# Two-layer trunk of differential, grouped-query and memory attention with gating

A Trainium2 kernel in Tile, and a series of changes to it. Each change is traced through the code, then its result is given.

For each of two layers the kernel projects normalised, transposed activations by weight chunks of 256 columns, each weight and activation split into a high and a low F32R part and multiplied in three terms by `mm3`. Rotated queries and keys go to DRAM scratch, values stay in SBUF as float16 pairs, and gates go to `g_scr`. The attention work is cut into `load`, `mx`, `unit`, `pv` and `fin` events, which `lay` gives times; they are sorted with the remaining projection steps and traced in that order. Pools with a fixed number of slots per tag hold the tiles, the PSUM pools `ps_e`, `ps_a` and `ps_b` having two slots each, and the framework derives the semaphores from tracked reads and writes and gives a slot back after the last reader. The layer ends with the output projection, whose weights lie in the `wo`, `wp` and `op` pools, followed by the post norm and the residual add.

## The inputs

The reference program's inputs, by name, type and shape:

~~~text
x: float32 [1, 1024, 1024]
mem: float32 [1, 256, 1024]
pre_norm: float32 [2, 1024]
w_in: float32 [2, 1024, 3072]
diff_lambda: float32 [2, 4, 32]
diff_subln: float32 [2, 64]
gqa_q_norm: float32 [2, 64]
gqa_k_norm: float32 [2, 64]
mem_norm: float32 [2, 1024]
w_mem_kv: float32 [2, 1024, 512]
w_out: float32 [2, 1024, 1024]
post_norm: float32 [2, 1024]
~~~

## The kernel

This version passes the check below.

~~~python
import math
from contextlib import ExitStack
import numpy as np
import concourse.bass as bass
import concourse.tile as tile
from concourse import bass_isa, mybir
from concourse.masks import make_identity
from concourse._compat import with_exitstack
F32 = mybir.dt.float32
F32R = mybir.dt.float32r
F16 = mybir.dt.float16
AF = mybir.ActivationFunctionType
ALU = mybir.AluOpType
AX = mybir.AxisListType
PSUM = bass.MemoryType.PSUM
DRAM = bass.MemoryType.DRAM
P = 128
D = 1024
S = 1024
NT = S // P
KT = D // P
DEPTH = 2
HD = 64
NM = 256
EPS = 1e-6
LN_TOP = 8.0 * math.log(2.0)
DQ, DK, DV, DG, GQ, GK, GV, GG, MQ, MG = 0, 384, 768, 1152, 1536, 1920, 2048, 2176, 2560, 2816
CHUNKS = {
    "dq0": ((DQ, 256),),
    "dq1": ((DQ + 256, 128), (GK, 128)),
    "dk0": ((DK, 256),),
    "dk1": ((DK + 256, 128), (GV, 128)),
    "dv0": ((DV, 256),),
    "dv1": ((DV + 256, 128), (MQ, 128)),
    "dg0": ((DG, 256),),
    "dg1": ((DG + 256, 128), (MG, 128)),
    "gq0": ((GQ, 256),),
    "gq1": ((GQ + 256, 128), (MQ + 128, 128)),
    "gg0": ((GG, 256),),
    "gg1": ((GG + 256, 128), (MG + 128, 128)),
}
FIRST = ("dq0", "dk0", "dv0")
REST = ("dg0", "dq1", "dk1", "dv1", "dg1", "gq0", "gq1", "gg0", "gg1")
NC = 256
W_BUFS = 14
WO_KEEP = 14
W_POOL = 4
E_BUFS = 6
PV_LAG = 2.3
FIN_LAG = 0.7
LO_DVE = (0, 4)
HI_ACT = (16, 16)
def raw(t):
    return t.bitcast(F32)
@with_exitstack
def trunk(ctx, tc, t_in, t_out):
    nc = tc.nc
    act, dve, pool, pe = nc.scalar, nc.vector, nc.gpsimd, nc.tensor
    x_d = t_in["x"].rearrange("b s d -> (b s) d")
    mem_d = t_in["mem"].rearrange("b s d -> (b s) d")
    out_d = t_out.rearrange("b s d -> (b s) d")
    const = ctx.enter_context(tc.tile_pool(name="const", bufs=1))
    dram = ctx.enter_context(tc.tile_pool(name="scr", bufs=1, space=DRAM))
    small = ctx.enter_context(tc.tile_pool(name="small", bufs=4))
    wr = ctx.enter_context(tc.tile_pool(name="wr", bufs=3))
    wp = ctx.enter_context(tc.tile_pool(name="wp", bufs=W_BUFS))
    big = ctx.enter_context(tc.tile_pool(name="big", bufs=16))
    ps_e = ctx.enter_context(tc.tile_pool(name="ps_e", bufs=2, space=PSUM))
    ps_a = ctx.enter_context(tc.tile_pool(name="ps_a", bufs=2, space=PSUM))
    ps_b = ctx.enter_context(tc.tile_pool(name="ps_b", bufs=2, space=PSUM))
    def open_pool(name, bufs=1, side=None):
        cm = tc.tile_pool(name=name, bufs=bufs, side=side, reuse_waits="tile")
        return cm, cm.__enter__()
    def close_pool(cm):
        cm.__exit__(None, None, None)
    ident = const.tile([P, P], F32, name="ident")
    make_identity(nc, ident)
    mhalf = const.tile([P, 8], F32, name="mhalf")
    dve.memset(mhalf, -0.5)
    lin = const.tile([P, 2, NT, 16], F32, name="lin")
    nc.sync.dma_start(out=lin, in_=t_in["lin_tab"])
    axt = const.tile([P, 2, NT, HD], F32, name="axt")
    nc.sync.dma_start(out=axt, in_=t_in["ax_tab"])
    wcount = [0]
    def load_piece(src, j, cols, p=None, tag="wt"):
        rt = wr.tile([P, 2, NC], F32, name="rt")
        off = 0
        for c0, n in cols:
            nc.sync.dma_start(
                out=rt[:, :, off:off + n],
                in_=src[j * 2 * P:(j + 1) * 2 * P, c0:c0 + n].rearrange("(a p) n -> p a n", p=P))
            off += n
        hi = (p or wp).tile([P, 2, NC], F32R, name=tag)
        lo = (p or wp).tile([P, 2, NC], F32R, name=tag if tag == "wt" else tag + "l")
        act.activation(hi, rt, AF.Copy)
        lo_eng = pool if wcount[0] % 16 < W_POOL else dve
        wcount[0] += 1
        lo_eng.tensor_sub(out=lo, in0=rt, in1=raw(hi))
        return hi, lo, rt
    def load_w(src, cols):
        return [load_piece(src, j, cols) for j in range(KT // 2)]
    def mm3(ps, lhi, llo, w):
        n = 0
        for kt in range(KT):
            hi, lo, _ = w[kt // 2]
            for a, b in ((lhi, hi), (lhi, lo), (llo, hi)):
                pe.matmul(ps, lhsT=a[:, kt, :], rhs=b[:, kt % 2, :], start=(n == 0), stop=(n == 3 * KT - 1))
                n += 1
    def rstd_of(ss, n, inv):
        u = small.tile([P, 8], F32, name="u")
        dve.tensor_scalar(out=u[:, :n], in0=ss, scalar1=inv, scalar2=EPS, op0=ALU.mult, op1=ALU.add)
        r = small.tile([P, 8], F32, name="r")
        pool.tensor_tensor(out=r[:, :n], in0=u[:, :n], in1=mhalf[:, :n], op=ALU.pow)
        return r
    def split_T(src, hi, lo, pp, tag):
        for h in range(2):
            ps = pp.tile([P, 512], F32, name=tag)
            for j in range(4):
                b = 4 * h + j
                pe.transpose(out=ps[:, j * P:(j + 1) * P], in_=src(b), identity=ident)
            v = ps.rearrange("p (b t) -> p b t", t=P)
            act.activation(hi[:, 4 * h:4 * h + 4, :], v, AF.Copy)
            dve.tensor_sub(out=lo[:, 4 * h:4 * h + 4, :], in0=v, in1=raw(hi)[:, 4 * h:4 * h + 4, :])
    def norm_T(xt, gbc, hn, hi, lo, pp, tag):
        ss = small.tile([P, 1], F32, name="ss")
        act.activation(hi.rearrange("p a b -> p (a b)"), xt, AF.Square, accum_out=ss)
        r = rstd_of(ss, 1, 1.0 / D)
        dve.scalar_tensor_tensor(out=hn, in0=xt, scalar=r[:, 0:1], in1=gbc, op0=ALU.mult, op1=ALU.mult)
        split_T(lambda b: hn[:, b * P:(b + 1) * P], hi, lo, pp, tag)
    def new_big():
        return big.tile([P, S], F32R, name="big")
    def new_xT():
        return [tuple(new_big().rearrange("p (k t) -> p k t", t=P) for _ in range(2)) for _ in range(NT)]
    def gain_max(gbc):
        g = const.tile([P, 1], F32, name="gmx", bufs=3)
        dve.tensor_reduce(out=g, in_=gbc, axis=AX.X, op=ALU.max, apply_absolute_value=True)
        return g
    def vscale(gmx, w, c0, c1):
        gm = small.tile([P, 8], F32, name="gm")
        for j, (_, _, rt) in enumerate(w):
            dve.tensor_reduce(out=gm[:, 1 + j:2 + j], in_=rt[:, :, c0:c1], axis=AX.XY, op=ALU.max,
                              apply_absolute_value=True)
        wm = small.tile([P, 2], F32, name="wm")
        dve.tensor_reduce(out=wm[:, 0:1], in_=gm[:, 1:5], axis=AX.X, op=ALU.max)
        pool.partition_all_reduce(out_ap=wm[:, 1:2], in_ap=wm[:, 0:1], channels=P,
                                  reduce_op=bass_isa.ReduceOp.max)
        c = const.tile([P, 4], F32, name="vc", bufs=6)
        dve.tensor_tensor(out=c[:, 2:3], in0=gmx, in1=wm[:, 1:2], op=ALU.mult)
        dve.tensor_scalar(out=c[:, 2:3], in0=c[:, 2:3], scalar1=1e-30, scalar2=0.0625, op0=ALU.max, op1=ALU.mult)
        dve.reciprocal(out=c[:, 0:1], in_=c[:, 2:3])
        dve.tensor_scalar(out=c[:, 1:2], in0=c[:, 2:3], scalar1=0.5, scalar2=None, op0=ALU.mult)
        return c
    def put_v(vt, ps, c, n):
        v = ps.rearrange("p (h d) -> p h d", d=HD)
        act.activation(vt[:, :, n, 0:HD], v, AF.Identity, scale=c[:, 0:1])
        dve.scalar_tensor_tensor(out=vt[:, :, n, 66:130], in0=v, scalar=c[:, 0:1], in1=vt[:, :, n, 0:HD],
                                 op0=ALU.mult, op1=ALU.subtract)
    x_scr = dram.tile([S, D], F32, name="x_scr")
    y_scr = dram.tile([P, NT, D], F32, name="y_scr")
    g_scr = dram.tile([P, 16, NT, HD], F32, name="g_scr")
    def scr2(name, nb, n=S):
        return [dram.tile([P, nb, n], F32, name=f"{name}{i}") for i in range(2)]
    scr = {"dq0": scr2("s_dqa", 2), "dq1": scr2("s_dqb", 2), "dk0": scr2("s_dka", 2), "dk1": scr2("s_dkb", 1),
           "gq0": scr2("s_gqa", 2), "gq1": scr2("s_gqb", 2), "dv1": scr2("s_mqa", 1), "mk": scr2("s_mka", 2, NM)}
    ones_d = dram.tile([2, S], F32, name="ones_d")
    xT = new_xT()
    w_next = None
    for l in range(DEPTH):
        lam0 = 0.8 - 0.6 * math.exp(-0.3 * l)
        w_in = t_in["w_in"][l]
        v_cm, vp = open_pool(f"v{l}", side="right")
        vd = vp.tile([P, 6, NT, 130], F16, name="vd")
        vg = vp.tile([P, 2, NT, 130], F16, name="vg")
        vm = vp.tile([P, 4, 2, 130], F16, name="vm")
        sc = {}
        for t in (vd, vg, vm):
            pool.memset(t[:, :, :, 64:66], 1.0)
        if l == 0:
            st_cm, stp = open_pool("start", bufs=3, side="right")
            gbc = stp.tile([P, D], F32, name="gbc", bufs=1)
            nc.sync.dma_start(out=gbc, in_=t_in["pre_norm"][l].partition_broadcast(P))
            gmx = gain_max(gbc)
            on = stp.tile([2, S], F32, name="on", bufs=1)
            dve.memset(on, 1.0)
            onr = stp.tile([2, S], F32R, name="onr", bufs=1)
            dve.tensor_copy(out=onr, in_=on)
            nc.sync.dma_start(out=ones_d, in_=raw(onr))
            for t in range(NT):
                xt = stp.tile([P, D], F32, name="xt")
                nc.sync.dma_start(out=xt, in_=x_d[t * P:(t + 1) * P, :])
                if t == 0:
                    w_next = load_w(w_in, CHUNKS[FIRST[0]])
                norm_T(xt, gbc, xt, xT[t][0], xT[t][1], ps_b, "pb")
            close_pool(st_cm)
        pj_cm, pj = open_pool(f"pj{l}", side="left")
        gains = {}
        for nm, key in (("q", "gqa_q_norm"), ("k", "gqa_k_norm")):
            g1 = pj.tile([P, HD], F32, name="gain" + nm)
            nc.sync.dma_start(out=g1, in_=t_in[key][l].partition_broadcast(P))
            gains[nm] = g1
        sub1 = pj.tile([P, HD], F32, name="sub1")
        nc.sync.dma_start(out=sub1, in_=t_in["diff_subln"][l].partition_broadcast(P))
        dve.tensor_scalar(out=sub1, in0=sub1, scalar1=0.5 * (1.0 - lam0), scalar2=None, op0=ALU.mult)
        def rope_out(nat, a, b, n):
            av = a.rearrange("p (g h d) -> p g h d", h=2, d=16)
            bv = b.rearrange("p (g h d) -> p g h d", h=2, d=16)
            nv = nat.rearrange("p (g h d) -> p g h d", h=2, d=16)
            dve.tensor_tensor(out=nv[:, :, 0, :], in0=av[:, :, 0, :], in1=bv[:, :, 1, :], op=ALU.subtract)
            dve.tensor_tensor(out=nv[:, :, 1, :], in0=av[:, :, 1, :], in1=bv[:, :, 0, :], op=ALU.add)
        def rope_lin(nat, ps, t, n):
            a = pj.tile([P, NC], F32, name="ra")
            b = pj.tile([P, NC], F32, name="rb")
            for i, o in ((0, a), (1, b)):
                dve.tensor_tensor(out=o[:, :n].rearrange("p (g d) -> p g d", d=16),
                                  in0=ps.rearrange("p (g d) -> p g d", d=16),
                                  in1=lin[:, i, t:t + 1, :].broadcast_to([P, n // 16, 16]), op=ALU.mult)
            rope_out(nat, a[:, :n], b[:, :n], n)
        def rope_ax(nat, ps, t, nh, gain):
            n = nh * HD
            sq = pj.tile([P, NC], F32, name="sq")
            xg = nat
            act.activation(sq[:, :n], ps, AF.Square)
            dve.tensor_tensor(out=xg[:, :n].rearrange("p (h d) -> p h d", d=HD),
                              in0=ps.rearrange("p (h d) -> p h d", d=HD),
                              in1=gain.unsqueeze(1).broadcast_to([P, nh, HD]), op=ALU.mult)
            ss = small.tile([P, 8], F32, name="ss8")
            dve.tensor_reduce(out=ss[:, :nh], in_=sq[:, :n].rearrange("p (h d) -> p h d", d=HD),
                              axis=AX.X, op=ALU.add)
            r = rstd_of(ss[:, :nh], nh, 1.0 / HD)
            def v3(x):
                return x[:, :n].rearrange("p (h d) -> p h d", d=HD)
            dve.tensor_tensor(out=v3(xg), in0=v3(xg), in1=r[:, :nh].unsqueeze(2).broadcast_to([P, nh, HD]),
                              op=ALU.mult)
            a = pj.tile([P, NC], F32, name="ra")
            b = pj.tile([P, NC], F32, name="rb")
            for i, o in ((0, a), (1, b)):
                dve.tensor_tensor(out=v3(o), in0=v3(xg), in1=axt[:, i, t:t + 1, :].broadcast_to([P, nh, HD]),
                                  op=ALU.mult)
            rope_out(nat, a[:, :n], b[:, :n], n)
        def put_T(nat, nb, sp, t):
            ps = ps_b.tile([P, 512], F32, name="pb")
            for j in range(nb):
                pe.transpose(out=ps[:, j * P:(j + 1) * P], in_=nat[:, j * P:(j + 1) * P], identity=ident)
            hi = pj.tile([P, 2, P], F32R, name="sh")
            lo = pj.tile([P, 2, P], F32R, name="sl")
            v = ps.rearrange("p (b t) -> p b t", t=P)[:, :nb, :]
            act.activation(hi[:, :nb, :], v, AF.Copy)
            dve.tensor_sub(out=lo[:, :nb, :], in0=v, in1=raw(hi)[:, :nb, :])
            nc.sync.dma_start(out=sp[0][:, :nb, t * P:(t + 1) * P], in_=raw(hi)[:, :nb, :])
            nc.sync.dma_start(out=sp[1][:, :nb, t * P:(t + 1) * P], in_=raw(lo)[:, :nb, :])
        gst = {}
        def put_gate(ps, t, c):
            th = pj.tile([P, NC], F32, name="sq")
            act.activation(th, ps, AF.Tanh, scale=0.5)
            if t % 2 == 0:
                gst[c] = pj.tile([P, 4, 2, HD], F32, name="gs")
            g = gst[c]
            dve.scalar_tensor_tensor(out=g[:, :, t % 2, :], in0=th.rearrange("p (h d) -> p h d", d=HD), scalar=1.0,
                                     in1=ps.rearrange("p (h d) -> p h d", d=HD), op0=ALU.add, op1=ALU.mult)
            nd = {"dg0": 4, "dg1": 2}.get(c, 0)
            if nd:
                pool.tensor_tensor(out=g[:, 0:nd, t % 2, :], in0=g[:, 0:nd, t % 2, :],
                                   in1=sub1.unsqueeze(1).broadcast_to([P, nd, HD]), op=ALU.mult)
            if t % 2 == 1:
                for h0, a, b in {"dg0": ((0, 0, 4),), "dg1": ((4, 0, 2), (12, 2, 4)),
                                 "gg0": ((6, 0, 4),), "gg1": ((10, 0, 2), (14, 2, 4))}[c]:
                    nc.sync.dma_start(out=g_scr[:, h0:h0 + b - a, t - 1:t + 1, :], in_=g[:, a:b])
        pend = []
        def flush():
            while pend:
                pend.pop(0)()
        def step(c, t, w):
            if c in FIRST:
                ps = ps_e.tile([P, D], F32, name="pe")[:, 0:NC]
            else:
                ps = ps_b.tile([P, 512], F32, name="pb")[:, 0:NC]
            mm3(ps, xT[t][0], xT[t][1], w)
            flush()
            if c[1] == "g":
                put_gate(ps, t, c)
                return
            if c == "dv0":
                put_v(vd[:, 0:4], ps, sc["d0"], t)
                return
            nat = pj.tile([P, NC], F32, name="nat", bufs=2)
            nb = 2
            if c in ("dq0", "dk0"):
                rope_lin(nat, ps, t, NC)
            elif c == "dq1":
                rope_lin(nat[:, 0:128], ps[:, 0:128], t, 128)
                rope_ax(nat[:, 128:256], ps[:, 128:256], t, 2, gains["k"])
            elif c == "dk1":
                rope_lin(nat[:, 0:128], ps[:, 0:128], t, 128)
                put_v(vg, ps[:, 128:256], sc["g"], t)
                nb = 1
            elif c == "dv1":
                put_v(vd[:, 4:6], ps[:, 0:128], sc["d1"], t)
                act.activation(nat[:, 0:128], ps[:, 128:256], AF.Copy)
                nb = 1
            elif c == "gq0":
                rope_ax(nat, ps, t, 4, gains["q"])
            elif c == "gq1":
                rope_ax(nat[:, 0:128], ps[:, 0:128], t, 2, gains["q"])
                act.activation(nat[:, 128:256], ps[:, 128:256], AF.Copy)
            pend.append(lambda: put_T(nat, nb, scr[c], t))
        def wscale(c, w):
            if c == "dv0":
                sc["d0"] = vscale(gmx, w, 0, 256)
            elif c == "dv1":
                sc["d1"] = vscale(gmx, w, 0, 128)
            elif c == "dk1":
                sc["g"] = vscale(gmx, w, 128, 256)
        def mem_chunk():
            mp_cm, mp = open_pool(f"mp{l}", side="right")
            lp = mp.tile([P, 4, 32], F32, name="lp")
            nc.sync.dma_start(out=lp.rearrange("p a d -> p (a d)"),
                              in_=t_in["diff_lambda"][l].rearrange("a d -> (a d)").partition_broadcast(P))
            lq = mp.tile([P, 2, 32], F32, name="lq")
            dve.tensor_tensor(out=lq, in0=lp[:, 0:4:2, :], in1=lp[:, 1:4:2, :], op=ALU.mult)
            le = small.tile([P, 2], F32, name="le")
            dve.tensor_reduce(out=le, in_=lq, axis=AX.X, op=ALU.add)
            act.activation(le, le, AF.Exp)
            lam = sc["lam"] = const.tile([P, 1], F32, name="lam", bufs=2)
            dve.scalar_tensor_tensor(out=lam, in0=le[:, 0:1], scalar=lam0, in1=le[:, 1:2],
                                     op0=ALU.add, op1=ALU.subtract)
            mg = mp.tile([P, D], F32, name="mg")
            nc.sync.dma_start(out=mg, in_=t_in["mem_norm"][l].partition_broadcast(P))
            mT = []
            for t in range(2):
                mt = mp.tile([P, D], F32, name="mt")
                nc.sync.dma_start(out=mt, in_=mem_d[t * P:(t + 1) * P, :])
                hi = mp.tile([P, KT, P], F32R, name=f"mh{t}")
                lo = mp.tile([P, KT, P], F32R, name=f"ml{t}")
                norm_T(mt, mg, mt, hi, lo, ps_b, "pb")
                mT.append((hi, lo))
            for half in range(2):
                w = load_w(t_in["w_mem_kv"][l], ((half * 256, 256),))
                if half:
                    sc["m"] = vscale(gain_max(mg), w, 0, 256)
                for t in range(2):
                    ps = ps_a.tile([P, 512], F32, name="pa")[:, 0:NC]
                    mm3(ps, mT[t][0], mT[t][1], w)
                    flush()
                    if half:
                        put_v(vm, ps, sc["m"], t)
                    else:
                        nat = pj.tile([P, NC], F32, name="nat", bufs=2)
                        act.activation(nat, ps, AF.Copy)
                        pend.append(lambda nat=nat, t=t: put_T(nat, 2, scr["mk"], t))
            close_pool(mp_cm)
        order = FIRST + REST
        W = {}
        def prefetch(n):
            if n < len(order) and order[n] not in W:
                W[order[n]] = load_w(w_in, CHUNKS[order[n]])
        if w_next is not None:
            W[order[0]] = w_next
            w_next = None
        for n, c in enumerate(FIRST):
            prefetch(n)
            wscale(c, W[c])
            for t in range(NT):
                step(c, t, W[c])
                if t == 2 and c != "dk0":
                    prefetch(n + 1)
            if c == "dk0":
                mem_chunk()
                prefetch(n + 1)
        sd = {}
        at_cm, at = open_pool(f"at{l}", side="right")
        sd_cm, sdp = open_pool(f"sd{l}", side="right")
        sd["q"] = [sdp.tile([P, S], F32R, name=f"sdq{i}") for i in range(2)]
        sd["k"] = [sdp.tile([P, S], F32R, name=f"sdk{i}") for i in range(2)]
        for i in range(2):
            nc.sync.dma_start(out=raw(sd["k"][i])[96:98, :], in_=ones_d)
        gm, wop = {}, {}
        def open_gm():
            flush()
            close_pool(pj_cm)
            gm["a"] = [new_big(), None]
            gm["b"] = [new_big(), None]
            gm["ka"], gm["kb"] = [None, None], [None, None]
            for i in range(2):
                r0 = 64 * i
                ka, kb = new_big(), new_big()
                nc.sync.dma_start(out=raw(ka)[0:64, :], in_=scr["dq1"][0][r0:r0 + 64, 1, :])
                nc.sync.dma_start(out=raw(ka)[64:128, :], in_=scr["dq1"][1][r0:r0 + 64, 1, :])
                nc.sync.dma_start(out=raw(kb)[0:64, :], in_=scr["dq1"][0][r0:r0 + 64, 1, :])
                nc.sync.dma_start(out=raw(kb)[64:66, :], in_=ones_d)
                gm["ka"][i], gm["kb"][i] = ka, kb
                if i == 0:
                    gm["ma"], gm["mb"] = new_big(), new_big()
                    mka, mkb = (new_big().rearrange("p (h k) -> p h k", k=NM) for _ in range(2))
                    for h in range(4):
                        r0 = 64 * (h % 2)
                        nc.sync.dma_start(out=raw(mka)[0:64, h, :], in_=scr["mk"][0][r0:r0 + 64, h // 2, :])
                        nc.sync.dma_start(out=raw(mka)[64:128, h, :], in_=scr["mk"][1][r0:r0 + 64, h // 2, :])
                        nc.sync.dma_start(out=raw(mkb)[0:64, h, :], in_=scr["mk"][0][r0:r0 + 64, h // 2, :])
                    nc.sync.dma_start(out=raw(mkb)[64:66, :, :].rearrange("p a b -> p (a b)"), in_=ones_d)
                    gm["mka"], gm["mkb"] = mka, mkb
                    gm["a"][1], gm["b"][1] = new_big(), new_big()
        def d_scale(h):
            cv = sc["d0" if h < 4 else "d1"]
            t = small.tile([P, 2], F32, name="scd")
            dve.tensor_scalar(out=t[:, 0:1], in0=cv[:, 1:2], scalar1=2.0, scalar2=None, op0=ALU.mult)
            dve.tensor_tensor(out=t[:, 1:2], in0=t[:, 0:1], in1=sc["lam"], op=ALU.mult)
            return t
        unit_no = [0, 0]
        def softmax_unit(ps, scale, kind):
            e = at.tile([P, 1024], F32, name="e32", bufs=3)
            act.activation(e, ps, AF.Exp, scale=scale)
            eh = at.tile([P, 1024], F16, name="eh", bufs=E_BUFS)
            el = at.tile([P, 1024], F16, name="el", bufs=E_BUFS)
            u = unit_no[kind]
            unit_no[kind] += 1
            if (u * HI_ACT[kind]) % 16 < HI_ACT[kind]:
                act.activation(eh, e, AF.Copy)
            else:
                dve.tensor_copy(out=eh, in_=e)
            if (u * LO_DVE[kind]) % 16 < LO_DVE[kind]:
                dve.tensor_sub(out=el, in0=e, in1=eh)
            else:
                pool.tensor_sub(out=el, in0=e, in1=eh)
            return eh, el
        def nm_rows(mx, n2, scale, dst):
            nm = small.tile([P, 16], F32, name="nm")
            if n2:
                dve.tensor_reduce(out=nm[:, 0:8], in_=mx, axis=AX.X, op=ALU.max)
                src = nm[:, 0:8]
            else:
                src = mx[:, :, 0]
            dve.tensor_scalar(out=nm[:, 8:16], in0=src, scalar1=-1.0, scalar2=LN_TOP / scale,
                              op0=ALU.mult, op1=ALU.add)
            nr = small.tile([P, 16], F32R, name="nr")
            dve.tensor_copy(out=nr[:, 0:8], in_=nm[:, 8:16])
            dve.tensor_sub(out=nr[:, 8:16], in0=nm[:, 8:16], in1=raw(nr)[:, 0:8])
            ps = ps_b.tile([P, 512], F32, name="pb")
            pe.transpose(out=ps[0:16, 0:P], in_=raw(nr), identity=ident)
            nT = small.tile([16, P], F32R, name="nT", bufs=2)
            dve.tensor_copy(out=nT, in_=ps[0:16, 0:P])
            for i in range(2):
                nc.sync.dma_start(out=dst(i).rearrange("p (a b) -> p a b", b=P), in_=raw(nT)[8 * i:8 * i + 8, :])
        class Item:
            pass
        def mk_d(m):
            it = Item()
            it.n_units, it.n_max = 8, 8
            it.key = ("d", m % 2)
            q, k = sd["q"][m % 2], sd["k"][m % 2]
            b, r0 = m // 4, 32 * (m % 4)
            scale = 32 ** -0.5
            st = {}
            def load():
                for i, s in enumerate((0, 1, 0)):
                    nc.sync.dma_start(out=raw(q)[32 * i:32 * i + 32, :], in_=scr[f"dq{b // 2}"][s][r0:r0 + 32, b % 2, :])
                for i, s in enumerate((0, 0, 1)):
                    nc.sync.dma_start(out=raw(k)[32 * i:32 * i + 32, :], in_=scr[f"dk{b // 2}"][s][r0:r0 + 32, b % 2, :])
            def mx(i):
                if i == 0:
                    st["mx"] = small.tile([P, 8, 2], F32, name="mx")
                for n in range(2):
                    ps = ps_a.tile([P, 512], F32, name="pa")
                    pe.matmul(ps, lhsT=q[0:96, i * P:(i + 1) * P], rhs=k[0:96, n * 512:(n + 1) * 512],
                              start=True, stop=True)
                    dve.tensor_reduce(out=st["mx"][:, i, n:n + 1], in_=ps, axis=AX.X, op=ALU.max)
                if i == 7:
                    nm_rows(st["mx"], True, scale, lambda j: raw(q)[96 + j:97 + j, :])
            def unit(u):
                j, h = u // 2, u % 2
                ps = ps_e.tile([P, 4, 256], F32, name="pe")
                for a in range(4):
                    kt = 4 * h + a
                    pe.matmul(ps[:, a, :], lhsT=k[0:98, kt * P:(kt + 1) * P], rhs=q[0:98, j * 256:(j + 1) * 256],
                              start=True, stop=True)
                st[u] = softmax_unit(ps.rearrange("p a b -> p (a b)"), scale, 0)
            def pv(u):
                if u % 2 == 0:
                    return
                j = u // 2
                es = (st.pop(u - 1), st.pop(u))
                o = ps_b.tile([P, 512], F32, name="pb")
                for i in range(2):
                    attend(o[:, i * 66:i * 66 + 66], vd[:, m // 2],
                           [tuple(x[:, (kt % 4) * 256 + i * P:(kt % 4) * 256 + (i + 1) * P] for x in es[kt // 4])
                            for kt in range(NT)])
                if j == 0 and m % 2 == 0:
                    o_d[m // 2] = sdp.tile([P, 2, NT, 66], F32, name="od")
                act.activation(o_d[m // 2][:, m % 2, 2 * j:2 * j + 2, 0:65],
                               o[:, 0:132].rearrange("p (i d) -> p i d", d=66)[:, :, 0:65], AF.Copy)
            def fin():
                if m % 2 == 1:
                    fin_d(m // 2)
            it.load, it.mx, it.unit, it.pv, it.fin = load, mx, unit, pv, fin
            return it
        def attend(o, v, es):
            n = len(es)
            for kt, (eh, el) in enumerate(es):
                pe.matmul(o[:, 0:65], lhsT=eh, rhs=v[:, kt, 0:65], start=(kt == 0), stop=False, skip_group_check=True)
                pe.matmul(o[:, 0:64], lhsT=eh, rhs=v[:, kt, 66:130], start=False, stop=False, skip_group_check=True)
                pe.matmul(o[:, 0:65], lhsT=el, rhs=v[:, kt, 0:65], start=False, stop=(kt == n - 1),
                          skip_group_check=True)
        o_d, o_g = {}, {}
        def gate_in(hd):
            g = at.tile([P, NT, HD], F32, name="gt", bufs=2)
            nc.sync.dma_start(out=g, in_=g_scr[:, hd])
            return g
        yst = {}
        def y_tile(hd):
            if hd % 2 == 0:
                yst[hd // 2] = at.tile([P, NT, 2, HD], F32, name="yst", bufs=2)
            return yst[hd // 2][:, :, hd % 2, :]
        def y_done(hd):
            if hd % 2 == 1:
                c = hd // 2 * P
                nc.sync.dma_start(out=y_scr[:, :, c:c + P], in_=yst.pop(hd // 2).rearrange("p t a d -> p t (a d)"))
        def fin_d(h):
            o = o_d.pop(h)
            g = gate_in(h)
            scd = d_scale(h)
            r = small.tile([P, 2, 8], F32, name="rz")
            dve.reciprocal(out=r, in_=o[:, :, :, 64])
            for i in range(2):
                dve.tensor_scalar(out=r[:, i], in0=r[:, i], scalar1=scd[:, i:i + 1], scalar2=None, op0=ALU.mult)
            t = [sdp.tile([P, NT, HD], F32, name="ft", bufs=2) for _ in range(2)]
            for i, eng in ((0, dve), (1, dve)):
                eng.tensor_tensor(out=t[i], in0=o[:, i, :, 0:64], in1=r[:, i].unsqueeze(2).broadcast_to([P, 8, HD]),
                                  op=ALU.mult)
            dve.tensor_sub(out=t[0], in0=t[0], in1=t[1])
            act.activation(t[1], t[0], AF.Square)
            ss = small.tile([P, 8], F32, name="ss8")
            dve.tensor_reduce(out=ss, in_=t[1], axis=AX.X, op=ALU.add)
            rs = rstd_of(ss, 8, 1.0 / HD)
            dve.tensor_mul(out=t[0], in0=t[0], in1=g)
            ys = y_tile(h)
            dve.tensor_tensor(out=ys, in0=t[0], in1=rs[:, :8].unsqueeze(2).broadcast_to([P, 8, HD]), op=ALU.mult)
            y_done(h)
        def fin_g(hd, cinv):
            o = o_g.pop(hd)
            g = gate_in(hd)
            r = small.tile([P, 8], F32, name="rg")
            dve.reciprocal(out=r, in_=o[:, :, 64])
            dve.tensor_scalar(out=r, in0=r, scalar1=cinv, scalar2=None, op0=ALU.mult)
            t = y_tile(hd)
            pool.tensor_mul(out=g, in0=g, in1=r.unsqueeze(2).broadcast_to([P, 8, HD]))
            pool.tensor_tensor(out=t, in0=o[:, :, 0:64], in1=g, op=ALU.mult)
            y_done(hd)
        def mk_g(g):
            it = Item()
            it.n_units, it.n_max = 8, 8
            it.key = ("g", g % 2)
            b, r0 = g // 2, 64 * (g % 2)
            src = [scr[f"gq{b // 2}"][i][r0:r0 + 64, b % 2, :] for i in range(2)]
            scale = HD ** -0.5
            st = {}
            def load():
                qa, qb = gm["a"][g % 2], gm["b"][g % 2]
                nc.sync.dma_start(out=raw(qa)[0:64, :], in_=src[0])
                nc.sync.dma_start(out=raw(qa)[64:128, :], in_=src[0])
                nc.sync.dma_start(out=raw(qb)[0:64, :], in_=src[1])
            def mx(i):
                qa, qb, kA, kB = gm["a"][g % 2], gm["b"][g % 2], gm["ka"][g // 3], gm["kb"][g // 3]
                if i == 0:
                    st["mx"] = small.tile([P, 8, 2], F32, name="mx")
                for n in range(2):
                    ps = ps_a.tile([P, 512], F32, name="pa")
                    pe.matmul(ps, lhsT=qa[:, i * P:(i + 1) * P], rhs=kA[:, n * 512:(n + 1) * 512],
                              start=True, stop=False)
                    pe.matmul(ps, lhsT=qb[0:64, i * P:(i + 1) * P], rhs=kB[0:64, n * 512:(n + 1) * 512],
                              start=False, stop=True)
                    dve.tensor_reduce(out=st["mx"][:, i, n:n + 1], in_=ps, axis=AX.X, op=ALU.max)
                if i == 7:
                    nm_rows(st["mx"], True, scale, lambda j: raw(qb)[64 + j:65 + j, :])
            def unit(u):
                j, h = u // 2, u % 2
                qa, qb, kA, kB = gm["a"][g % 2], gm["b"][g % 2], gm["ka"][g // 3], gm["kb"][g // 3]
                ps = ps_e.tile([P, 4, 256], F32, name="pe")
                for a in range(4):
                    kt = 4 * h + a
                    qs = slice(j * 256, (j + 1) * 256)
                    pe.matmul(ps[:, a, :], lhsT=kA[:, kt * P:(kt + 1) * P], rhs=qa[:, qs], start=True, stop=False)
                    pe.matmul(ps[:, a, :], lhsT=kB[0:66, kt * P:(kt + 1) * P], rhs=qb[0:66, qs],
                              start=False, stop=True)
                st[u] = softmax_unit(ps.rearrange("p a b -> p (a b)"), scale, 1)
            def pv(u):
                if u % 2 == 0:
                    return
                j = u // 2
                es = (st.pop(u - 1), st.pop(u))
                o = ps_b.tile([P, 512], F32, name="pb")
                for i in range(2):
                    attend(o[:, i * 66:i * 66 + 66], vg[:, g // 3],
                           [tuple(x[:, (kt % 4) * 256 + i * P:(kt % 4) * 256 + (i + 1) * P] for x in es[kt // 4])
                            for kt in range(NT)])
                if j == 0:
                    o_g[6 + g] = wop["p"].tile([P, NT, 66], F32, name="og", bufs=2)
                act.activation(o_g[6 + g][:, 2 * j:2 * j + 2, 0:65],
                               o[:, 0:132].rearrange("p (i d) -> p i d", d=66)[:, :, 0:65], AF.Copy)
            it.load, it.mx, it.unit, it.pv = load, mx, unit, pv
            it.fin = lambda: fin_g(6 + g, sc["g"][:, 1:2])
            return it
        def mk_m(h):
            it = Item()
            it.n_units, it.n_max = 2, 4
            it.key = ("m", 0)
            b, r0 = h // 2, 64 * (h % 2)
            src = [scr["dv1" if b == 0 else "gq1"][i][r0:r0 + 64, b, :] for i in range(2)]
            scale = HD ** -0.5
            st = {}
            def load():
                ma, mb, mka, mkb = gm["ma"], gm["mb"], gm["mka"], gm["mkb"]
                nc.sync.dma_start(out=raw(ma)[0:64, :], in_=src[0])
                nc.sync.dma_start(out=raw(ma)[64:128, :], in_=src[0])
                nc.sync.dma_start(out=raw(mb)[0:64, :], in_=src[1])
            def mx(i):
                ma, mb, mka, mkb = gm["ma"], gm["mb"], gm["mka"], gm["mkb"]
                if i == 0:
                    st["mx"] = small.tile([P, 8, 2], F32, name="mx")
                ps = ps_a.tile([P, 512], F32, name="pa")
                for n in range(2):
                    qs = slice((2 * i + n) * P, (2 * i + n + 1) * P)
                    pe.matmul(ps[:, n * NM:(n + 1) * NM], lhsT=ma[:, qs], rhs=mka[:, h, :], start=True, stop=False)
                    pe.matmul(ps[:, n * NM:(n + 1) * NM], lhsT=mb[0:64, qs], rhs=mkb[0:64, h, :],
                              start=False, stop=True)
                dve.tensor_reduce(out=st["mx"][:, 2 * i:2 * i + 2, 0], in_=ps.rearrange("p (a b) -> p a b", b=NM),
                                  axis=AX.X, op=ALU.max)
                if i == 3:
                    nm_rows(st["mx"], False, scale, lambda j: raw(mb)[64 + j:65 + j, :])
            def unit(u):
                ma, mb, mka, mkb = gm["ma"], gm["mb"], gm["mka"], gm["mkb"]
                ps = ps_e.tile([P, 2, 512], F32, name="pe")
                qs = slice(u * 512, (u + 1) * 512)
                for kt in range(2):
                    ks = slice(kt * P, (kt + 1) * P)
                    pe.matmul(ps[:, kt, :], lhsT=mka[:, h, ks], rhs=ma[:, qs], start=True, stop=False)
                    pe.matmul(ps[:, kt, :], lhsT=mkb[0:66, h, ks], rhs=mb[0:66, qs], start=False, stop=True)
                st[u] = softmax_unit(ps.rearrange("p a b -> p (a b)"), scale, 1)
            def pv(u):
                e = st.pop(u)
                o = ps_b.tile([P, 512], F32, name="pb")
                for i in range(4):
                    attend(o[:, i * 66:i * 66 + 66], vm[:, h],
                           [tuple(x[:, kt * 512 + i * P:kt * 512 + (i + 1) * P] for x in e) for kt in range(2)])
                if u == 0:
                    o_g[12 + h] = wop["p"].tile([P, NT, 66], F32, name="og", bufs=2)
                act.activation(o_g[12 + h][:, 4 * u:4 * u + 4, 0:65],
                               o[:, 0:264].rearrange("p (i d) -> p i d", d=66)[:, :, 0:65], AF.Copy)
            it.load, it.mx, it.unit, it.pv = load, mx, unit, pv
            it.fin = lambda: fin_g(12 + h, sc["m"][:, 1:2])
            return it
        ds = [mk_d(m) for m in range(12)]
        gs = []
        for i in range(6):
            gs.append(mk_g(i))
            if i < 4:
                gs.append(mk_m(i))
        ev = []
        free_at = {}
        def lay(items, dt, t0, lat, early):
            start = t0
            for n, it in enumerate(items):
                w = it.n_max * dt
                ld = max(early, start - lat - w - 6, free_at.get(it.key, -1e9) + 0.1)
                free_at[it.key] = start + (it.n_units - 1) * dt
                m0 = max(start - lat - w, ld + 1.0)
                dm = min(dt, (start - lat - m0) / it.n_max)
                for i in range(it.n_max):
                    ev.append((m0 + i * dm, it.mx, i))
                ev.append((ld, it.load, None))
                for u in range(it.n_units):
                    ev.append((start + u * dt, it.unit, u))
                    ev.append((start + u * dt + PV_LAG, it.pv, u))
                ev.append((start + (it.n_units - 1) * dt + PV_LAG + FIN_LAG, it.fin, None))
                start += it.n_units * dt
        t0 = -10.0
        dt = 90.0 / (NT * len(REST))
        for n, c in enumerate(REST):
            ev.append((t0 + n * NT * dt - 0.6, lambda c=c: wscale(c, W[c]), None))
            for t in range(NT):
                ev.append((t0 + (n * NT + t) * dt, lambda c=c, t=t: step(c, t, W[c]), None))
            ev.append((t0 + (n * NT + 2) * dt + 0.1, lambda n=n: prefetch(len(FIRST) + n + 1), None))
        t_gm = t0 + len(REST) * NT * dt + 0.01
        lay(ds, 1.0, 0.0, 3.0, -1e9)
        t_d_end = 95.0 + PV_LAG + FIN_LAG
        lay(gs, 1.0, 97.0, 3.0, t_gm + 0.1)
        ev.append((t_gm, open_gm, None))
        w_out = t_in["w_out"][l]
        wo = {}
        worder = [(j, n) for j in range(4) for n in range(4)]
        def end_d():
            close_pool(sd_cm)
            wop["cm"], wop["p"] = open_pool(f"wo{l}", bufs=WO_KEEP)
        def pre_wo(k):
            j, n = worder[k]
            wo[j, n] = load_piece(w_out, j, ((n * NC, NC),), wop["p"] if k < WO_KEEP // 2 else None)
        ev.append((t_d_end + 0.01, end_d, None))
        npre = WO_KEEP // 2 + 4
        for k in range(npre):
            ev.append((t_d_end + 4 + 3 * k, lambda k=k: pre_wo(k), None))
        ev.sort(key=lambda e: e[0])
        for _, fn, a in ev:
            fn() if a is None else fn(a)
        close_pool(at_cm)
        close_pool(v_cm)
        last = l == DEPTH - 1
        if not last:
            xT_n = new_xT()
        op_cm, op = open_pool(f"op{l}", side="right")
        for j, n in worder[npre:]:
            wo[j, n] = load_piece(w_out, j, ((n * NC, NC),), op, f"wo{j}{n}")
        post = op.tile([P, D], F32, name="post")
        nc.sync.dma_start(out=post, in_=t_in["post_norm"][l].partition_broadcast(P))
        if not last:
            pre = op.tile([P, D], F32, name="pre")
            nc.sync.dma_start(out=pre, in_=t_in["pre_norm"][l + 1].partition_broadcast(P))
            gmx = gain_max(pre)
        xsrc = x_d if l == 0 else x_scr
        yT = {}
        def prep(t):
            yt = op.tile([P, D], F32, name="yt", bufs=2)
            nc.sync.dma_start(out=yt, in_=y_scr[:, t, :])
            hi = op.tile([P, KT, P], F32R, name="yh", bufs=2)
            lo = op.tile([P, KT, P], F32R, name="yl", bufs=2)
            split_T(lambda b: yt[:, b * P:(b + 1) * P], hi, lo, ps_a, "pa")
            yT[t] = (hi, lo)
        def tail(t, z):
            xr = op.tile([P, D], F32, name="xr", bufs=2)
            nc.sync.dma_start(out=xr, in_=xsrc[t * P:(t + 1) * P, :])
            hn = op.tile([P, D], F32, name="hn", bufs=2)
            ss = small.tile([P, 1], F32, name="ss")
            act.activation(hn, z, AF.Square, accum_out=ss)
            r = rstd_of(ss, 1, 1.0 / D)
            dve.scalar_tensor_tensor(out=hn, in0=z, scalar=r[:, 0:1], in1=post, op0=ALU.mult, op1=ALU.mult)
            pool.tensor_add(out=xr, in0=xr, in1=hn)
            dst = out_d if last else x_scr
            nc.sync.dma_start(out=dst[t * P:(t + 1) * P, :], in_=xr)
            return xr
        pend_n = []
        prep(0)
        for t in range(NT):
            if t + 1 < NT:
                prep(t + 1)
            z = ps_e.tile([P, D], F32, name="pe")
            hi, lo = yT.pop(t)
            for n in range(4):
                mm3(z[:, n * NC:(n + 1) * NC], hi, lo, [wo[j, n] for j in range(4)])
            for f in pend_n:
                f()
            pend_n = []
            xr = tail(t, z)
            if not last:
                def nx(t=t, xr=xr):
                    hn = op.tile([P, D], F32, name="hn", bufs=2)
                    norm_T(xr, pre, hn, xT_n[t][0], xT_n[t][1], ps_b, "pb")
                pend_n.append(nx)
        if not last:
            w_next = load_w(t_in["w_in"][l + 1], CHUNKS[FIRST[0]])
        for f in pend_n:
            f()
        close_pool(op_cm)
        close_pool(wop["cm"])
        if not last:
            xT = xT_n
_INS = ["x", "mem", "pre_norm", "w_in", "diff_lambda", "diff_subln", "gqa_q_norm", "gqa_k_norm",
        "mem_norm", "w_mem_kv", "w_out", "post_norm"]
def _tables():
    f32 = np.float32
    inv = f32(10000.0) ** (-np.arange(0, 32, 2, dtype=f32) / f32(32))
    tok = np.arange(S)
    def cs(pos):
        ang = (pos.astype(f32)[:, None] * inv[None, :]).astype(f32).astype(np.float64)
        return np.cos(ang).astype(f32), np.sin(ang).astype(f32)
    def lay(a):
        return a.reshape(NT, P, -1).transpose(1, 0, 2)
    lin = np.stack([lay(a) for a in cs(tok)], axis=1)
    rc, rs = cs(tok // 64)
    cc, csn = cs(tok % 64)
    ax = np.stack([lay(np.concatenate([a, a, b, b], axis=1)) for a, b in ((rc, cc), (rs, csn))], axis=1)
    return {"lin_tab": np.ascontiguousarray(lin), "ax_tab": np.ascontiguousarray(ax)}
def kernel(**inputs):
    import concourse.bacc as _bacc
    from concourse.bass_utils import run_bass_kernel_spmd as _run
    nc = _bacc.Bacc("TRN2", target_bir_lowering=False, num_devices=1)
    arrays = {name: np.ascontiguousarray(inputs[name]) for name in _INS}
    arrays.update(_tables())
    args = {name: nc.dram_tensor(f"in_{name}", a.shape, mybir.dt.from_np(a.dtype), kind="ExternalInput").ap()
            for name, a in arrays.items()}
    out = nc.dram_tensor("out_0", (1, S, D), F32, kind="ExternalOutput").ap()
    with tile.TileContext(nc, schedule_with_timeline_sim=True) as tc:
        trunk(tc, args, out)
    r = _run(nc, [{f"in_{name}": a for name, a in arrays.items()}], core_ids=[0])
    return r.results[0]["out_0"]
~~~

## The check

Each version is built for the chip and then run in the instruction-level simulator with its race detector on. The run must end, and the outputs must be finite and agree with the reference within bounds. A version can fail by a data race (a PSUM bank conflict among them), a semaphore race, a deadlock, NaN or inf, wrong values, a read of memory that it has not written, or a refusal by the build. The simulator fills memory that was never written with NaN and refuses most reads of bytes that still belong to an earlier tile. Tile gives a tile its slot at its first write; tiles of one tag take their slots in the order in which the code first writes them, while other ready work may be reordered; a deadlock over slots is found when the kernel is built.

## Change 1, to the kernel above

~~~diff
--- before.py
+++ after.py
@@ -229,12 +229,13 @@
             r = rstd_of(ss[:, :nh], nh, 1.0 / HD)
             def v3(x):
                 return x[:, :n].rearrange("p (h d) -> p h d", d=HD)
-            dve.tensor_tensor(out=v3(xg), in0=v3(xg), in1=r[:, :nh].unsqueeze(2).broadcast_to([P, nh, HD]),
-                              op=ALU.mult)
+            dve.tensor_tensor(out=v3(sq), in0=ps.rearrange("p (h d) -> p h d", d=HD),
+                              in1=r[:, :nh].unsqueeze(2).broadcast_to([P, nh, HD]), op=ALU.mult)
+            dve.tensor_tensor(out=v3(sq), in0=v3(sq), in1=gain.unsqueeze(1).broadcast_to([P, nh, HD]), op=ALU.mult)
             a = pj.tile([P, NC], F32, name="ra")
             b = pj.tile([P, NC], F32, name="rb")
             for i, o in ((0, a), (1, b)):
-                dve.tensor_tensor(out=v3(o), in0=v3(xg), in1=axt[:, i, t:t + 1, :].broadcast_to([P, nh, HD]),
+                dve.tensor_tensor(out=v3(o), in0=v3(sq), in1=axt[:, i, t:t + 1, :].broadcast_to([P, nh, HD]),
                                   op=ALU.mult)
             rope_out(nat, a[:, :n], b[:, :n], n)
         def put_T(nat, nb, sp, t):
~~~

In `rope_ax` the normalised head is now built in `sq`, from `ps` times `r` and then times `gain`, and the table multiplies read `sq`; the gain product in `xg` stays. Two things are to be checked: whether the `tensor_reduce` into `ss` has read every square before `sq` is overwritten, and whether `ps` still holds the projection when it is read again.

`Square` on `act` writes `sq[:, :n]`, and `dve.tensor_reduce` reads that range into `ss[:, :nh]`. `rstd_of` turns `ss` into `r` through `u` and the `pow` on `pool`. The new first multiply takes `r[:, :nh]` as `in1` and writes `v3(sq)`, so its own operand puts it after the reduce. No square is overwritten early, and the second multiply works in place on equal indices, leaving `ps * r * gain`.

`ps` is the `pb` tile that `mm3` filled with 24 matmuls. Its readers in `rope_ax` are now `Square`, the `xg` product and the new multiply, and the slot is given back only after all of them. The chain to `r` uses `sq`, `small` tiles and `mhalf` and no other `pb` tile, so the longer hold closes no circle and `ps` still holds the projection.

The product in `xg` has no reader: `rope_out` writes `nv[:, :, 0, :]` and `nv[:, :, 1, :]`, which together cover every column it was given.

Verdict: it passes the check.

Result: the version passed the check.

## Change 2, to the kernel above

~~~diff
--- before.py
+++ after.py
@@ -369,9 +369,9 @@
         sd = {}
         at_cm, at = open_pool(f"at{l}", side="right")
         sd_cm, sdp = open_pool(f"sd{l}", side="right")
-        sd["q"] = [sdp.tile([P, S], F32R, name=f"sdq{i}") for i in range(2)]
-        sd["k"] = [sdp.tile([P, S], F32R, name=f"sdk{i}") for i in range(2)]
-        for i in range(2):
+        sd["q"] = [sdp.tile([P, S], F32R, name=f"sdq{i}") for i in range(3)]
+        sd["k"] = [sdp.tile([P, S], F32R, name=f"sdk{i}") for i in range(3)]
+        for i in range(3):
             nc.sync.dma_start(out=raw(sd["k"][i])[96:98, :], in_=ones_d)
         gm, wop = {}, {}
         def open_gm():
@@ -409,8 +409,8 @@
         def softmax_unit(ps, scale, kind):
             e = at.tile([P, 1024], F32, name="e32", bufs=3)
             act.activation(e, ps, AF.Exp, scale=scale)
-            eh = at.tile([P, 1024], F16, name="eh", bufs=E_BUFS)
-            el = at.tile([P, 1024], F16, name="el", bufs=E_BUFS)
+            eh = at.tile([P, 1024], F16, name="eh", bufs=4)
+            el = at.tile([P, 1024], F16, name="el", bufs=4)
             u = unit_no[kind]
             unit_no[kind] += 1
             if (u * HI_ACT[kind]) % 16 < HI_ACT[kind]:
~~~

The `sd` pool gets a third query tile and a third key tile, and `eh` and `el` go from six slots to four. Two things are to be checked: whether four slots hold every `eh` and `el` tile until its `pv` has read it, and whether the larger `sd` pool fits in SBUF beside the other open pools.

`softmax_unit` fills one `eh` and one `el` tile per unit, and `pv` acts on odd `u` only, reading units `u - 1` and `u`. In `lay` units 0 to 3 stand at `start` to `start` + 3, `pv(1)` at 1 + 2.3 = 3.3, and unit 4 at 4. Four pairs are live at the peak, and the fifth is written after `pv(1)` in code order. `mk_m` reads each unit by itself and has 2 units, so the parity is kept; at the switch at 97.0 three pairs are live before the `pv` at 97.3. Four slots serve, and each awaited release stands earlier in the code.

A slot of `eh` or `el` is 2 KiB, so `at` shrinks by 2 × 2 × 2 = 8 KiB, from 48 to 40. Two more [128, 1024] tiles take `sd` from 24.125 to 32.125 KiB. Both pools stand on the right, and their sum stays 72.125 KiB beside unchanged neighbours.

`mk_d` still indexes by `m % 2`, so the third pair feeds nothing.

Verdict: it passes the check.

Result: the version passed the check.

## Change 3, on top of change 2

~~~diff
--- before.py
+++ after.py
@@ -445,8 +445,8 @@
         def mk_d(m):
             it = Item()
             it.n_units, it.n_max = 8, 8
-            it.key = ("d", m % 2)
-            q, k = sd["q"][m % 2], sd["k"][m % 2]
+            it.key = ("d", m % 3)
+            q, k = sd["q"][m % 3], sd["k"][m % 3]
             b, r0 = m // 4, 32 * (m % 4)
             scale = 32 ** -0.5
             st = {}
@@ -522,7 +522,7 @@
             for i in range(2):
                 dve.tensor_scalar(out=r[:, i], in0=r[:, i], scalar1=scd[:, i:i + 1], scalar2=None, op0=ALU.mult)
             t = [sdp.tile([P, NT, HD], F32, name="ft", bufs=2) for _ in range(2)]
-            for i, eng in ((0, dve), (1, dve)):
+            for i, eng in ((0, pool), (1, dve)):
                 eng.tensor_tensor(out=t[i], in0=o[:, i, :, 0:64], in1=r[:, i].unsqueeze(2).broadcast_to([P, 8, HD]),
                                   op=ALU.mult)
             dve.tensor_sub(out=t[0], in0=t[0], in1=t[1])
@@ -530,9 +530,9 @@
             ss = small.tile([P, 8], F32, name="ss8")
             dve.tensor_reduce(out=ss, in_=t[1], axis=AX.X, op=ALU.add)
             rs = rstd_of(ss, 8, 1.0 / HD)
-            dve.tensor_mul(out=t[0], in0=t[0], in1=g)
+            pool.tensor_mul(out=t[0], in0=t[0], in1=g)
             ys = y_tile(h)
-            dve.tensor_tensor(out=ys, in0=t[0], in1=rs[:, :8].unsqueeze(2).broadcast_to([P, 8, HD]), op=ALU.mult)
+            pool.tensor_tensor(out=ys, in0=t[0], in1=rs[:, :8].unsqueeze(2).broadcast_to([P, 8, HD]), op=ALU.mult)
             y_done(h)
         def fin_g(hd, cinv):
             o = o_g.pop(hd)
@@ -668,8 +668,8 @@
                 ev.append((ld, it.load, None))
                 for u in range(it.n_units):
                     ev.append((start + u * dt, it.unit, u))
-                    ev.append((start + u * dt + PV_LAG, it.pv, u))
-                ev.append((start + (it.n_units - 1) * dt + PV_LAG + FIN_LAG, it.fin, None))
+                    ev.append((start + u * dt + 2.3, it.pv, u))
+                ev.append((start + (it.n_units - 1) * dt + 3.0, it.fin, None))
                 start += it.n_units * dt
         t0 = -10.0
         dt = 90.0 / (NT * len(REST))
~~~

The `mk_d` items rotate over three query and key tiles, three `fin_d` operations move to `pool`, and the lags in `lay` become literals. Two things are to be checked: whether each `load` follows the last read of its `sd` tiles and the writes of its `scr` block, and whether every operand of the moved `fin_d` operations lies where `pool` can reach it.

Item m starts at 8m. Its tile pair was used before by item m - 3, whose last unit stands at 8(m - 3) + 7 = 8m - 17. `free_at` puts `ld` at 8m - 16.9, so the `load` is later in the code, and the tracked edge holds it until that unit's matmuls have read `q` and `k`. Rows 96:98 of the third key tile hold ones from the `range(3)` loop. Items 0 to 7 read `dq0` and `dk0`, written before the `ev` loop. Item 8 loads at 47.1 from `dq1` and `dk1`, whose last `put_T` calls are flushed at 10 and 20.

In `fin_d`, `o` and `t` come from `sdp`, `r` and `rs` from `small`, `g` and `ys` from `at`, all in SBUF. The Trainium skill's page "PSUM — Partial Sum Buffer" bars GpSimd from PSUM, and `act` copied the sums out of it in `pv`.

The lags 2.3 and 3.0 equal `PV_LAG` and `PV_LAG + FIN_LAG`, so the last `fin` at 98.0 precedes `end_d` at 98.01.

Verdict: it passes the check.

Result: the version passed the check.

## Change 4, on top of change 3

~~~diff
--- before.py
+++ after.py
@@ -43,11 +43,7 @@
 REST = ("dg0", "dq1", "dk1", "dv1", "dg1", "gq0", "gq1", "gg0", "gg1")
 NC = 256
 W_BUFS = 14
-WO_KEEP = 14
-W_POOL = 4
-E_BUFS = 6
-PV_LAG = 2.3
-FIN_LAG = 0.7
+WO_KEEP = 18
 LO_DVE = (0, 4)
 HI_ACT = (16, 16)
 def raw(t):
@@ -81,7 +77,6 @@
     nc.sync.dma_start(out=lin, in_=t_in["lin_tab"])
     axt = const.tile([P, 2, NT, HD], F32, name="axt")
     nc.sync.dma_start(out=axt, in_=t_in["ax_tab"])
-    wcount = [0]
     def load_piece(src, j, cols, p=None, tag="wt"):
         rt = wr.tile([P, 2, NC], F32, name="rt")
         off = 0
@@ -91,11 +86,9 @@
                 in_=src[j * 2 * P:(j + 1) * 2 * P, c0:c0 + n].rearrange("(a p) n -> p a n", p=P))
             off += n
         hi = (p or wp).tile([P, 2, NC], F32R, name=tag)
-        lo = (p or wp).tile([P, 2, NC], F32R, name=tag if tag == "wt" else tag + "l")
+        lo = (p or wp).tile([P, 2, NC], F32R, name=tag)
         act.activation(hi, rt, AF.Copy)
-        lo_eng = pool if wcount[0] % 16 < W_POOL else dve
-        wcount[0] += 1
-        lo_eng.tensor_sub(out=lo, in0=rt, in1=raw(hi))
+        pool.tensor_sub(out=lo, in0=rt, in1=raw(hi))
         return hi, lo, rt
     def load_w(src, cols):
         return [load_piece(src, j, cols) for j in range(KT // 2)]
@@ -205,8 +198,8 @@
             av = a.rearrange("p (g h d) -> p g h d", h=2, d=16)
             bv = b.rearrange("p (g h d) -> p g h d", h=2, d=16)
             nv = nat.rearrange("p (g h d) -> p g h d", h=2, d=16)
-            dve.tensor_tensor(out=nv[:, :, 0, :], in0=av[:, :, 0, :], in1=bv[:, :, 1, :], op=ALU.subtract)
-            dve.tensor_tensor(out=nv[:, :, 1, :], in0=av[:, :, 1, :], in1=bv[:, :, 0, :], op=ALU.add)
+            pool.tensor_tensor(out=nv[:, :, 0, :], in0=av[:, :, 0, :], in1=bv[:, :, 1, :], op=ALU.subtract)
+            pool.tensor_tensor(out=nv[:, :, 1, :], in0=av[:, :, 1, :], in1=bv[:, :, 0, :], op=ALU.add)
         def rope_lin(nat, ps, t, n):
             a = pj.tile([P, NC], F32, name="ra")
             b = pj.tile([P, NC], F32, name="rb")
@@ -218,23 +211,20 @@
         def rope_ax(nat, ps, t, nh, gain):
             n = nh * HD
             sq = pj.tile([P, NC], F32, name="sq")
-            xg = nat
             act.activation(sq[:, :n], ps, AF.Square)
-            dve.tensor_tensor(out=xg[:, :n].rearrange("p (h d) -> p h d", d=HD),
-                              in0=ps.rearrange("p (h d) -> p h d", d=HD),
-                              in1=gain.unsqueeze(1).broadcast_to([P, nh, HD]), op=ALU.mult)
             ss = small.tile([P, 8], F32, name="ss8")
             dve.tensor_reduce(out=ss[:, :nh], in_=sq[:, :n].rearrange("p (h d) -> p h d", d=HD),
                               axis=AX.X, op=ALU.add)
             r = rstd_of(ss[:, :nh], nh, 1.0 / HD)
             def v3(x):
                 return x[:, :n].rearrange("p (h d) -> p h d", d=HD)
-            dve.tensor_tensor(out=v3(xg), in0=v3(xg), in1=r[:, :nh].unsqueeze(2).broadcast_to([P, nh, HD]),
-                              op=ALU.mult)
+            dve.tensor_tensor(out=v3(sq), in0=ps.rearrange("p (h d) -> p h d", d=HD),
+                              in1=r[:, :nh].unsqueeze(2).broadcast_to([P, nh, HD]), op=ALU.mult)
+            dve.tensor_tensor(out=v3(sq), in0=v3(sq), in1=gain.unsqueeze(1).broadcast_to([P, nh, HD]), op=ALU.mult)
             a = pj.tile([P, NC], F32, name="ra")
             b = pj.tile([P, NC], F32, name="rb")
             for i, o in ((0, a), (1, b)):
-                dve.tensor_tensor(out=v3(o), in0=v3(xg), in1=axt[:, i, t:t + 1, :].broadcast_to([P, nh, HD]),
+                dve.tensor_tensor(out=v3(o), in0=v3(sq), in1=axt[:, i, t:t + 1, :].broadcast_to([P, nh, HD]),
                                   op=ALU.mult)
             rope_out(nat, a[:, :n], b[:, :n], n)
         def put_T(nat, nb, sp, t):
@@ -270,10 +260,7 @@
             while pend:
                 pend.pop(0)()
         def step(c, t, w):
-            if c in FIRST:
-                ps = ps_e.tile([P, D], F32, name="pe")[:, 0:NC]
-            else:
-                ps = ps_b.tile([P, 512], F32, name="pb")[:, 0:NC]
+            ps = ps_a.tile([P, 512], F32, name="pa")[:, 0:NC]
             mm3(ps, xT[t][0], xT[t][1], w)
             flush()
             if c[1] == "g":
@@ -680,7 +667,7 @@
             ev.append((t0 + (n * NT + 2) * dt + 0.1, lambda n=n: prefetch(len(FIRST) + n + 1), None))
         t_gm = t0 + len(REST) * NT * dt + 0.01
         lay(ds, 1.0, 0.0, 3.0, -1e9)
-        t_d_end = 95.0 + PV_LAG + FIN_LAG
+        t_d_end = 96.0 + 2.5
         lay(gs, 1.0, 97.0, 3.0, t_gm + 0.1)
         ev.append((t_gm, open_gm, None))
         w_out = t_in["w_out"][l]
@@ -693,7 +680,7 @@
             j, n = worder[k]
             wo[j, n] = load_piece(w_out, j, ((n * NC, NC),), wop["p"] if k < WO_KEEP // 2 else None)
         ev.append((t_d_end + 0.01, end_d, None))
-        npre = WO_KEEP // 2 + 4
+        npre = WO_KEEP // 2 + 3
         for k in range(npre):
             ev.append((t_d_end + 4 + 3 * k, lambda k=k: pre_wo(k), None))
         ev.sort(key=lambda e: e[0])
~~~

`WO_KEEP`, `npre` and `t_d_end` change, `step` uses `ps_a`, `rope_ax` normalises in `sq`, residuals and `rope_out` move to `pool`, and `load_piece` gives `hi` and `lo` one tag. Two things are to be checked: whether `end_d` runs after the last `fin_d`, and whether every pool given to `load_piece` has slots for `hi` and `lo` together until `mm3` has read both.

The last `fin_d` belongs to item 11, which starts at 88: 88 + 7 + 3.0 = 98.0. `end_d` stands at 98.5 + 0.01. The first place holds.

`load_piece` names both `hi` and `lo` by `tag`. In `wop["p"]` that is `wt` with 18 slots for 9 pieces, 18 tiles; pieces 9 to 11 put 6 tiles into the 14 slots of `wp`. Both serve. `npre` is 9 + 3 = 12, so `worder[12:]` sends `(3, 0)` to `(3, 3)` to `op` under `f"wo{j}{n}"`, and `open_pool` gives `op` `bufs=1`: one slot for two tiles.

For `wo30`, `act.activation(hi, rt, AF.Copy)` takes the slot. `pool.tensor_sub` must write `lo` into the same slot, yet it reads `raw(hi)`, and `hi` is released only after that read. The subtraction waits for itself. `wo31` and `wo32` stop likewise, and the three pieces keep all 3 `rt` slots, so the fourth's DMA waits. `mm3` for `t` = 0 never gets its `lo`, and later `prep` tiles queue behind.

Verdict: it deadlocks.

Result: the version deadlocked.

~~~text
DeadlockException: Deadlock detected!
Tile rt_12201 (needed by I-12202, InstDMACopy from kernel.py::84) is waiting for a slot of tag 'rt' (without tag= or offset=, a tile's tag is its name) of pool 'wr' (bufs=3); all of that tag's slots are held by rt_12183, rt_12189, rt_12195.
Tile wo30_12186 (needed by I-12188, InstTensorTensor from kernel.py::91) is waiting for a slot of tag 'wo30' (without tag= or offset=, a tile's tag is its name) of pool 'op0' (bufs=1); all of that tag's slots are held by wo30_12185.
Tile wo31_12192 (needed by I-12194, InstTensorTensor from kernel.py::91) is waiting for a slot of tag 'wo31' (without tag= or offset=, a tile's tag is its name) of pool 'op0' (bufs=1); all of that tag's slots are held by wo31_12191.
[cut]
~~~

## Change 5, to the kernel above

~~~diff
--- before.py
+++ after.py
@@ -530,9 +530,9 @@
             ss = small.tile([P, 8], F32, name="ss8")
             dve.tensor_reduce(out=ss, in_=t[1], axis=AX.X, op=ALU.add)
             rs = rstd_of(ss, 8, 1.0 / HD)
-            dve.tensor_mul(out=t[0], in0=t[0], in1=g)
+            pool.tensor_mul(out=t[0], in0=t[0], in1=g)
             ys = y_tile(h)
-            dve.tensor_tensor(out=ys, in0=t[0], in1=rs[:, :8].unsqueeze(2).broadcast_to([P, 8, HD]), op=ALU.mult)
+            pool.tensor_tensor(out=ys, in0=t[0], in1=rs[:, :8].unsqueeze(2).broadcast_to([P, 8, HD]), op=ALU.mult)
             y_done(h)
         def fin_g(hd, cinv):
             o = o_g.pop(hd)
@@ -668,8 +668,8 @@
                 ev.append((ld, it.load, None))
                 for u in range(it.n_units):
                     ev.append((start + u * dt, it.unit, u))
-                    ev.append((start + u * dt + PV_LAG, it.pv, u))
-                ev.append((start + (it.n_units - 1) * dt + PV_LAG + FIN_LAG, it.fin, None))
+                    ev.append((start + u * dt + 2.3, it.pv, u))
+                ev.append((start + (it.n_units - 1) * dt + 3.0, it.fin, None))
                 start += it.n_units * dt
         t0 = -10.0
         dt = 90.0 / (NT * len(REST))
~~~

The last two multiplies of `fin_d` move from `dve` to `pool`, and `lay` uses literal lags of 2.3 and 3.0. Two things are to be checked: whether `t[0]`, `g`, `rs` and `ys` all lie in memory that `pool` can access, and whether the literal lags keep each `fin` after its last `pv` and before `end_d` closes `sd_cm`.

`t[0]` is an `ft` tile of `sdp`, `g` is a `gt` tile of `at`, `rs` is a `small` tile from `rstd_of`, and `ys` is a view of `yst` in `at`. All four lie in SBUF, which `pool` reaches. `Square` on `act` reads `t[0]` before the first multiply overwrites it, kept in order by a tracked write-after-read edge. The Trainium skill's page "GPSIMD Engine Reference" gives core k partitions 16k to 16k + 15 of each instruction. Both multiplies are elementwise by partition, so the second reads from `t[0]` what its own core wrote.

The last unit of an eight-unit item, as every `mk_d` item is, stands at `start` + 7, so its last `pv` is at `start` + 9.3 and its `fin` at `start` + 10.0. These are the values of `PV_LAG` 2.3 and `FIN_LAG` 0.7 added. Item 11 starts at 88: `pv` at 97.3 and `fin` at 98.0. `t_d_end` is 95.0 + 2.3 + 0.7 = 98.0, and `end_d` stands 0.01 later, so `sd_cm` closes after every `fin_d` has been traced.

Verdict: it passes the check.

Result: the version passed the check.
